# Final residual addition of the second feed-forward stage: last quarter of the last token tile moved to the tensor engine, with its semaphores, scratch diagonal and output store

A Trainium2 kernel in raw Bass, reviewed for correctness before it was run.

## The reference

~~~python
import jax, jax.numpy as jnp
from jax import lax
import numpy as np
D_MODEL = 2048
BATCH = 1
SEQ = 256
DEPTH = 1
MLA_HEADS = 8
MLA_Q_RANK = 512
MLA_KV_RANK = 256
MLA_NOPE_DIM = 128
MLA_ROPE_DIM = 64
MLA_V_DIM = 128
MLA_QK_DIM = MLA_NOPE_DIM + MLA_ROPE_DIM
MLA_Q_BLOCK = 128
MOBA_HEADS = 8
MOBA_HEAD_DIM = 128
MOBA_BLOCK = 256
MOBA_TOPK = 3
MOBA_Q_CHUNK = 32
MLA_WIDTH = MLA_HEADS * MLA_V_DIM
MOBA_WIDTH = MOBA_HEADS * MOBA_HEAD_DIM
MIX_WIDTH = MLA_WIDTH + MOBA_WIDTH
IN_SPLITS = (MLA_Q_RANK, MLA_KV_RANK, MLA_ROPE_DIM, MOBA_WIDTH, MOBA_WIDTH, MOBA_WIDTH)
IN_PROJ_DIM = sum(IN_SPLITS)
FFN_DIM = 5632
ROPE_THETA = 10000.0
NORM_EPS = 1e-6
NEG_INF = -1e30
kernel_name = "hymba_mla_moba_macaron_block"
def rms_norm(x, g):
    xf = x.astype(jnp.float32)
    y = xf * lax.rsqrt(jnp.mean(xf * xf, axis=-1, keepdims=True) + NORM_EPS)
    return (y * g.astype(jnp.float32)).astype(x.dtype)
def rope_tables(seq, dim):
    inv = 1.0 / (ROPE_THETA ** (jnp.arange(0, dim, 2, dtype=jnp.float32) / dim))
    ang = jnp.arange(seq, dtype=jnp.float32)[:, None] * inv[None, :]
    return jnp.cos(ang), jnp.sin(ang)
def apply_rope(x, cos, sin):
    half = x.shape[-1] // 2
    x1, x2 = x[..., :half], x[..., half:]
    c = cos.astype(x.dtype)
    s = sin.astype(x.dtype)
    return jnp.concatenate([x1 * c - x2 * s, x2 * c + x1 * s], axis=-1)
def swiglu(x, w_gate, w_up, w_down):
    return (jax.nn.silu(x @ w_gate) * (x @ w_up)) @ w_down
def mla_attention(c_q, c_kv, k_rope_raw, g_q, g_kv, w_uq, w_ukv):
    B, S, _ = c_q.shape
    H = MLA_HEADS
    q = (rms_norm(c_q, g_q) @ w_uq).reshape(B, S, H, MLA_QK_DIM).transpose(0, 2, 1, 3)
    kv = (rms_norm(c_kv, g_kv) @ w_ukv).reshape(B, S, H, MLA_NOPE_DIM + MLA_V_DIM).transpose(0, 2, 1, 3)
    q_nope, q_pe = q[..., :MLA_NOPE_DIM], q[..., MLA_NOPE_DIM:]
    k_nope, v = kv[..., :MLA_NOPE_DIM], kv[..., MLA_NOPE_DIM:]
    cos, sin = rope_tables(S, MLA_ROPE_DIM)
    q_pe = apply_rope(q_pe, cos, sin)
    k_pe = apply_rope(k_rope_raw[:, None], cos, sin)
    q = jnp.concatenate([q_nope, q_pe], axis=-1)
    k = jnp.concatenate([k_nope, jnp.broadcast_to(k_pe, (B, H, S, MLA_ROPE_DIM))], axis=-1)
    scale = MLA_QK_DIM ** -0.5
    nq = S // MLA_Q_BLOCK
    qb = q.reshape(B, H, nq, MLA_Q_BLOCK, MLA_QK_DIM).transpose(2, 0, 1, 3, 4)
    key_pos = jnp.arange(S)
    def block(args):
        qi, i = args
        s = jnp.einsum('bhqd,bhkd->bhqk', qi, k).astype(jnp.float32) * scale
        qpos = i * MLA_Q_BLOCK + jnp.arange(MLA_Q_BLOCK)
        s = jnp.where(key_pos[None, :] <= qpos[:, None], s, NEG_INF)
        p = jax.nn.softmax(s, axis=-1).astype(v.dtype)
        return jnp.einsum('bhqk,bhkd->bhqd', p, v)
    out = lax.map(block, (qb, jnp.arange(nq)))
    return out.transpose(1, 0, 3, 2, 4).reshape(B, S, H * MLA_V_DIM)
def moba_attention(q, k, v):
    B, S, _ = q.shape
    H, D, L = MOBA_HEADS, MOBA_HEAD_DIM, MOBA_BLOCK
    q = q.reshape(B, S, H, D).transpose(0, 2, 1, 3)
    k = k.reshape(B, S, H, D).transpose(0, 2, 1, 3)
    v = v.reshape(B, S, H, D).transpose(0, 2, 1, 3)
    cos, sin = rope_tables(S, D)
    q = apply_rope(q, cos, sin)
    k = apply_rope(k, cos, sin)
    nb = -(-S // L)
    pad = nb * L - S
    kp = jnp.pad(k, ((0, 0), (0, 0), (0, pad), (0, 0)))
    vp = jnp.pad(v, ((0, 0), (0, 0), (0, pad), (0, 0)))
    kb = kp.reshape(B, H, nb, L, D)
    vb = vp.reshape(B, H, nb, L, D)
    k_mean = jnp.mean(kb.astype(jnp.float32), axis=3)
    gate = jnp.einsum('bhsd,bhnd->bhsn', q.astype(jnp.float32), k_mean)
    q_blk = jnp.arange(S) // L
    past = jnp.arange(nb)[None, :] < q_blk[:, None]
    gate = jnp.where(past, gate, NEG_INF)
    n_sel = max(1, min(MOBA_TOPK, nb - 1))
    _, sel = lax.top_k(gate, n_sel)
    sel_valid = jnp.arange(n_sel)[None, :] < q_blk[:, None]
    gather = jax.vmap(jax.vmap(lambda blocks, idx: blocks[idx]))
    scale = D ** -0.5
    nc = S // MOBA_Q_CHUNK
    def chunk(c):
        t0 = c * MOBA_Q_CHUNK
        qc = lax.dynamic_slice_in_dim(q, t0, MOBA_Q_CHUNK, axis=2)
        idx = lax.dynamic_slice_in_dim(sel, t0, MOBA_Q_CHUNK, axis=2)
        valid = lax.dynamic_slice_in_dim(sel_valid, t0, MOBA_Q_CHUNK, axis=0)
        kg = gather(kb, idx)
        vg = gather(vb, idx)
        own0 = (t0 // L) * L
        k_own = lax.dynamic_slice_in_dim(kp, own0, L, axis=2)
        v_own = lax.dynamic_slice_in_dim(vp, own0, L, axis=2)
        s_sel = jnp.einsum('bhqd,bhqkld->bhqkl', qc, kg).astype(jnp.float32) * scale
        s_sel = jnp.where(valid[None, None, :, :, None], s_sel, NEG_INF)
        s_sel = s_sel.reshape(B, H, MOBA_Q_CHUNK, n_sel * L)
        s_own = jnp.einsum('bhqd,bhld->bhql', qc, k_own).astype(jnp.float32) * scale
        qpos = t0 + jnp.arange(MOBA_Q_CHUNK)
        kpos = own0 + jnp.arange(L)
        s_own = jnp.where(kpos[None, :] <= qpos[:, None], s_own, NEG_INF)
        p = jax.nn.softmax(jnp.concatenate([s_sel, s_own], axis=-1), axis=-1).astype(v.dtype)
        p_sel = p[..., :n_sel * L].reshape(B, H, MOBA_Q_CHUNK, n_sel, L)
        p_own = p[..., n_sel * L:]
        return (jnp.einsum('bhqkl,bhqkld->bhqd', p_sel, vg)
                + jnp.einsum('bhql,bhld->bhqd', p_own, v_own))
    out = lax.map(chunk, jnp.arange(nc))
    return out.transpose(1, 0, 3, 2, 4).reshape(B, S, H * D)
def setup_inputs(seed: int = 0) -> dict:
    key = jax.random.key(seed)
    ks = jax.random.split(key, 24)
    def w(k, fan_in, fan_out):
        return jax.random.normal(k, (DEPTH, fan_in, fan_out), jnp.float32) * fan_in ** -0.5
    def g(k, n):
        return 1.0 + 0.02 * jax.random.normal(k, (DEPTH, n), jnp.float32)
    return {
        "x": jax.random.normal(ks[0], (BATCH, SEQ, D_MODEL), jnp.float32),
        "ffn1_pre_g": g(ks[1], D_MODEL),
        "ffn1_w_gate": w(ks[2], D_MODEL, FFN_DIM),
        "ffn1_w_up": w(ks[3], D_MODEL, FFN_DIM),
        "ffn1_w_down": w(ks[4], FFN_DIM, D_MODEL),
        "ffn1_post_g": g(ks[5], D_MODEL),
        "mix_pre_g": g(ks[6], D_MODEL),
        "w_in": w(ks[7], D_MODEL, IN_PROJ_DIM),
        "mla_q_norm_g": g(ks[8], MLA_Q_RANK),
        "mla_kv_norm_g": g(ks[9], MLA_KV_RANK),
        "mla_w_uq": w(ks[10], MLA_Q_RANK, MLA_HEADS * MLA_QK_DIM),
        "mla_w_ukv": w(ks[11], MLA_KV_RANK, MLA_HEADS * (MLA_NOPE_DIM + MLA_V_DIM)),
        "mla_out_g": g(ks[12], MLA_WIDTH),
        "moba_out_g": g(ks[13], MOBA_WIDTH),
        "w_out": w(ks[14], MIX_WIDTH, D_MODEL),
        "mix_post_g": g(ks[15], D_MODEL),
        "ffn2_pre_g": g(ks[16], D_MODEL),
        "ffn2_w_gate": w(ks[17], D_MODEL, FFN_DIM),
        "ffn2_w_up": w(ks[18], D_MODEL, FFN_DIM),
        "ffn2_w_down": w(ks[19], FFN_DIM, D_MODEL),
        "ffn2_post_g": g(ks[20], D_MODEL),
    }
def reference(x, ffn1_pre_g, ffn1_w_gate, ffn1_w_up, ffn1_w_down, ffn1_post_g,
              mix_pre_g, w_in, mla_q_norm_g, mla_kv_norm_g, mla_w_uq, mla_w_ukv,
              mla_out_g, moba_out_g, w_out, mix_post_g,
              ffn2_pre_g, ffn2_w_gate, ffn2_w_up, ffn2_w_down, ffn2_post_g):
    cuts = list(np.cumsum(IN_SPLITS)[:-1])
    for l in range(DEPTH):
        h = swiglu(rms_norm(x, ffn1_pre_g[l]), ffn1_w_gate[l], ffn1_w_up[l], ffn1_w_down[l])
        x = x + 0.5 * rms_norm(h, ffn1_post_g[l])
        u = rms_norm(x, mix_pre_g[l])
        c_q, c_kv, k_rope, q_m, k_m, v_m = jnp.split(u @ w_in[l], cuts, axis=-1)
        a = mla_attention(c_q, c_kv, k_rope, mla_q_norm_g[l], mla_kv_norm_g[l],
                          mla_w_uq[l], mla_w_ukv[l])
        m = moba_attention(q_m, k_m, v_m)
        y = jnp.concatenate([rms_norm(a, mla_out_g[l]), rms_norm(m, moba_out_g[l])], axis=-1) @ w_out[l]
        x = x + rms_norm(y, mix_post_g[l])
        h = swiglu(rms_norm(x, ffn2_pre_g[l]), ffn2_w_gate[l], ffn2_w_up[l], ffn2_w_down[l])
        x = x + 0.5 * rms_norm(h, ffn2_post_g[l])
    return x
_drawn_inputs = setup_inputs
def setup_inputs(seed=0):
    import zlib
    import numpy as np
    out = dict(_drawn_inputs(seed))
    spreads = {}
    factors = {'ffn1_pre_g': 3.056,
     'ffn1_post_g': 4.423,
     'mla_q_norm_g': 6.387,
     'mla_kv_norm_g': 4.056,
     'mla_out_g': 22.667,
     'moba_out_g': 21.73,
     'mix_post_g': 10.629,
     'ffn2_pre_g': 19.875,
     'ffn2_post_g': 35.069}
    for name, (base, spread) in spreads.items():
        noise = np.random.default_rng([zlib.crc32(name.encode()), seed]).standard_normal(out[name].shape)
        drawn = base * np.exp(spread * noise) if base else spread * noise
        out[name] = __import__('jax').numpy.asarray(drawn.astype(out[name].dtype))
    for name, factor in factors.items():
        out[name] = (out[name] * factor).astype(out[name].dtype)
    return out
~~~

## The kernel before

This version passed the check below.

Parts that the change does not touch are left out, as marked.

~~~python
from collections import namedtuple
from contextlib import ExitStack
import numpy as np
import concourse.bass as bass
from concourse import mybir
P = 128
TILES = 2
TOKENS = P * TILES
D = 2048
DC = D // P
FFN = 5632
FB = 256
N_FB = FFN // FB
FC = FFN // P
HEADS = 8
HD = 128
ROPE = 64
Q_RANK, KV_RANK = 512, 256
QC, KVC = Q_RANK // P, KV_RANK // P
BANK = 512
RAW = 4
PIECE = 2048
WARM = 16
SCRATCH = 1024
ALIGN_PAD = 896
DENSE = 4
UNITS = (N_FB - DENSE) // 2
PAIRS, D_PAIRS = 5, 3
W_CHUNKS, D_CHUNKS = 2 * PAIRS, 2 * D_PAIRS
PLAIN_CHUNKS = (DC - W_CHUNKS) // 2
OPERAND, D_OPERAND, PLAIN_WIDTH = PAIRS * BANK, D_PAIRS * BANK, PLAIN_CHUNKS * BANK
EPS = 1e-6
MASKED = -1e30
MOBA_SCALE = float(HD) ** -0.5
MLA_SCALE = float(HD + ROPE) ** -0.5
IN_BLOCKS, UQ_BLOCKS, UKV_BLOCKS, OUT_BLOCKS = 8, 4, 4, 4
LAT = KV_RANK + ROPE
UQ_WIDTH = 2 * (HD + ROPE)
GU1 = 0
DOWN1 = GU1 + 4 * N_FB
DP = 32
IN = DOWN1 + DP
UQ = IN + 4 * IN_BLOCKS
UKV = UQ + UQ_BLOCKS
OUT = UKV + UKV_BLOCKS
GU2 = OUT + 4 * OUT_BLOCKS
DOWN2 = GU2 + 4 * N_FB
PIECES = DOWN2 + DP
HALF = DP // 2
B_GU1 = 0
B_IN = B_GU1 + N_FB
B_UQ = B_IN + IN_BLOCKS
B_UKV = B_UQ + UQ_BLOCKS
B_OUT = B_UKV + UKV_BLOCKS
B_GU2 = B_OUT
T_GU1 = 0
T_CQ = T_GU1 + N_FB
T_CKV = T_CQ + 1
T_QK = T_CKV + 1
T_UQ = T_QK + 4
T_UKV = T_UQ + UQ_BLOCKS
# ... lines 62 to 64 left out
G_Q, G_KV = 4 * DC, 4 * DC + QC
G_ROWS = 4 * DC + QC + KVC
VAR_STEPS, LAST_SUMS = 2 * (1 + 2 + 1 + 1 + 1 + 1 + 1 + OUT_BLOCKS + 1 + 1), 28
MOBA_TAB, MLA_TAB = 3 * HD // 2, 3 * ROPE // 2
(R_PRE1, R_POST1, R_PRE_MIX, R_Q, R_KV, R_MOBA, R_MLA, R_POST_MIX, R_PRE2, R_POST2) = range(10)
ALU = mybir.AluOpType
ACT = mybir.ActivationFunctionType
# ... lines 72 to 75 left out
PLAIN = 4
# ... lines 77 to 81 left out
FIRST, SECOND, LAST, TAIL = (Unit(n, n % 2 == 0) for n in (1, 2, UNITS, UNITS + 1))
LOOPS = (UNITS - 3) // 2
# ... lines 84 to 89 left out
L_A, L_B, L_C, L_D = range(PLAIN)
PLAIN_ROW = {L_D: 0, L_A: 1, L_B: 2, L_C: 3}
O_P3, O_P1, O_P7, O_P6, O_P2, O_P5, O_P4 = range(5, 12)
B_0, B_1, B_2, B_3 = range(12, 16)
MADE = {L_A: -1, L_B: 0, O_P2: 1, O_P6: 2, L_C: 3, O_P5: 4, O_P4: 5, L_D: 6}
USED = {L_A: 0, O_P2: 1, L_B: 2, O_P6: 3, L_C: 4, O_P5: 5, O_P4: 6, L_D: 7}
MADE_FIRST = {B_0: 0, B_1: 1, O_P2: 2, B_2: 3, O_P6: 4, O_P5: 5, B_3: 6, O_P4: 7, L_D: 8}
USED_FIRST = {B_0: 0, O_P2: 1, B_1: 2, O_P6: 3, B_2: 4, O_P5: 5, B_3: 6, O_P4: 7, L_D: 8}
MADE_TAIL = {L_A: -1, L_B: 0, L_C: 1}
USED_TAIL = {L_A: 0, L_B: 1, L_C: 2}
OP_COUNT = {O_P3: 1, O_P1: 2, O_P7: 3}
OP_TURN = {O_P3: 1, O_P1: 0, O_P2: 1, O_P7: 0, O_P6: 1, O_P5: 0, O_P4: 1}
A11, A21, A12, A22 = range(4)
S1, S2, S3, S4 = range(4)
FAR_BANK, X_BANK = 0, 5
R11, R12, R21, R22 = range(4)
D_ORDER = (O_P1, O_P3, O_P2, O_P7, O_P5, O_P6, O_P4)
D_GROUPS = 4
D_STEPS = len(D_ORDER) * D_GROUPS
D_HALF = D_STEPS // 2
QUAD_LOADS = UNITS + D_GROUPS
SIDE_A11, SIDE_SUMS, SIDE_REST = range(3)
QUAD_AT = {R22: 0, R11: 1, R21: 2, R12: 3}
DOWN_QUAD_AT = {R22: 0, R11: 1, R21: 2, R12: 3}
OP_RAW = {O_P1: R11, O_P3: R22, O_P7: R22, O_P6: R11, O_P5: R12, O_P2: R21, O_P4: R21}
DOWN_RAW = {O_P1: R11, O_P3: R22, O_P7: R22, O_P6: R11, O_P5: R12, O_P2: R21, O_P4: R21}
def build_layer(nc, x, xT_in, stream, paired, gains, post_gains, rope, out):
    ctx = ExitStack()
    with ctx:
        def sb(name, shape, dt=F32, stack=ctx):
            return stack.enter_context(nc.sbuf_tensor(name, shape, dt))
        def sem(name):
            return ctx.enter_context(nc.semaphore(name))
# ... lines 123 to 213 left out
        with ExitStack() as s:
            hid = sb("hid", [P, TILES, FB], F32, s)
        sb("end_pad", [P, 64])
        sumsq = sb("sumsq", [P, TILES, 4])
        var = sb("var", [P, 10, TILES])
        peak = sb("peak", [P, 2, TILES])
        shift = sb("shift", [P, 2, TILES])
        total = sb("total", [P, 2, TILES])
        rtotal = sb("rtotal", [P, 2, TILES])
        sb("hid_rest", [P, TILES * FB - 128])
        ident = sb("ident", [P, P])
        mask = sb("mask", [P, 2 * P])
        gain = sb("gain", [P, G_ROWS])
        rs = sb("rs", [P, 10, TILES])
        minus_half = sb("minus_half", [P, TILES])
        inv = sb("inv", [P, 2, TILES])
        first_root = sb("first_root", [P, 1])
        kept3 = raw[:, RAW, PLAIN_WIDTH:]
        rs_rows = raw[:, RAW, PLAIN_WIDTH:PLAIN_WIDTH + TOKENS].rearrange("p (t n) -> p t n", t=TILES)
        junk_mix = probs[:, 0, 0:256].bitcast(BF16)
        banks = ctx.enter_context(nc.psum_tensor("banks", [P, 8, BANK], F32))
        xT_landed = [sem(f"xT_landed{k}") for k in range(4)]
        rows_landed = [sem(f"rows_landed{t}") for t in range(TILES)]
        gains_landed = sem("gains_landed")
        tab_landed = sem("tab_landed")
        rows_spilled = sem("rows_spilled")
        gain_row_landed = sem("gain_row_landed")
        raw_landed = [sem(f"raw_landed{s}") for s in range(RAW)]
        stored = sem("stored")
        zeroed = sem("zeroed")
        consts_made = sem("consts_made")
        mask_cleared = sem("mask_cleared")
        hi_ready = sem("hi_ready")
        lo_ready = sem("lo_ready")
        mix_hi_half = sem("mix_hi_half")
        mix_lo_half = sem("mix_lo_half")
        hid_hi_ready = sem("hid_hi_ready")
# ... lines 251 to 292 left out
        hid_lo_ready = sem("hid_lo_ready")
        down_hi_ready = sem("down_hi_ready")
        down_lo_ready = sem("down_lo_ready")
        down_used = sem("down_used")
        down_sum_ready = sem("down_sum_ready")
        side_summed = sem("side_summed")
        side_hi_ready = sem("side_hi_ready")
        side_ready = sem("side_ready")
        end_kept = sem("end_kept")
        end_step = sem("end_step")
        end_added = sem("end_added")
        y_scaled = sem("y_scaled")
        last_bank_done = sem("last_bank_done")
        last_hid_ready = sem("last_hid_ready")
        last_hi_ready = sem("last_hi_ready")
        last_lo_ready = sem("last_lo_ready")
        last_var_ready = sem("last_var_ready")
        last_rs_ready = sem("last_rs_ready")
        scores_ready = sem("scores_ready")
        peaked = sem("peaked")
        shifted = sem("shifted")
        probs_ready = sem("probs_ready")
        probs_turned = sem("probs_turned")
        probs_kept = sem("probs_kept")
        head_ready = sem("head_ready")
        totalled = sem("totalled")
        head_out = sem("head_out")
        x_dram = x.rearrange("b (t p) d -> p (b t) d", p=P)
        out_dram = out.rearrange("b (t p) d -> p (b t) d", p=P)
        def cut(t, slot, chunks, width):
            return t[:, slot, 0:chunks * width].rearrange("p (c n) -> p c n", c=chunks)
        def result(block, t):
            return banks[:, 2 * (block % 2) + t, :]
        def tile_of(t):
            return slice(t * P, (t + 1) * P)
        def quarter(k):
            return slice(k * BANK, (k + 1) * BANK)
        def down_banks(half, t):
# ... lines 331 to 492 left out
        def _(sp):
# ... lines 494 to 581 left out
            def load_rows_again(stage, t):
                kept_rows = x_dram if stage == DOWN1 else out_dram
                sp.dma_start(rows[:, t, :], kept_rows[:, t, :]).then_inc(rows_landed[t], 16)
            def load_down_stage(stage, gain_row_use):
                sp.wait_ge(lo_ready, stage + 1)
# ... lines 587 to 633 left out
            def load_gain_row(n, uses):
                sp.wait_ge(y_scaled, uses)
                sp.dma_start(gain_row[:, :], post_gains[n, :].partition_broadcast(P)).then_inc(gain_row_landed, 16)
            def load_tokens(first, end, landed):
# ... lines 638 to 651 left out
            for t in range(TILES):
                sp.dma_start(rows[:, t, :], x_dram[:, t, :]).then_inc(rows_landed[t], 16)
            for n in range(RAW + 1, 3 * RAW):
                load(piece(n))
            load_units(GU1)
            load_down_stage(DOWN1, 0)
            load_mix_first()
            for n in range(4, 8):
                load(piece(IN + n), 4 * LAT)
            load_from(IN + 8, IN + 12)
            load_gain_row(1, 4)
            load_from(IN + 12, UQ)
            for n in range(UQ_BLOCKS):
                load(piece(UQ + n), QC * UQ_WIDTH)
            for n in range(UKV_BLOCKS):
                load(piece(UKV + n), KVC * BANK)
            load_from(OUT, GU2 + 3 * RAW)
            load_units(GU2)
            load_down_stage(DOWN2, 2)
            for t in range(TILES):
                for k in range(2):
                    cols = slice(k * D // 2, (k + 1) * D // 2)
                    sp.wait_ge(rows_ready, 24 + 2 * t + k + 1)
                    sp.dma_start(out_dram[:, t, cols], rows[:, t, cols]).then_inc(stored, 16)
            sp.wait_ge(stored, 16 * 2 * TILES)
        @block.gpsimd
        def _(pool):
            nc.gpsimd.memset(mask[:, :], 0.0).then_inc(mask_cleared, 1)
            nc.gpsimd.memset(ident[:, :], 0.0)
            nc.gpsimd.memset(minus_half[:, :], -0.5).then_inc(zeroed, 1)
            pool.wait_ge(zeroed, 1)
            nc.gpsimd.affine_select(out=ident[:, :], in_=ident[:, :], compare_op=ALU.not_equal, fill=1.0,
                                    base=0, pattern=[[-1, P]], channel_multiplier=1)
            nc.gpsimd.affine_select(out=mask[:, P:2 * P], in_=mask[:, P:2 * P], compare_op=ALU.is_ge,
                                    fill=MASKED, base=0, pattern=[[-1, P]], channel_multiplier=1)\
              .then_inc(consts_made, 1)
            nc.gpsimd.memset(first_root[:, :], 1.0).then_inc(root_cleared, 1)
            pool.wait_ge(root_cleared, 1)
            nc.gpsimd.tensor_tensor(first_root[:, :], first_root[:, :], minus_half[:, 0:1], ALU.pow)
            steps, sums = [0], [0]
            def step(ins):
                ins.then_inc(var_ready, 1)
                steps[0] += 1
                pool.wait_ge(var_ready, steps[0])
            def inverse_rms(job, parts, width, factor, col=0):
                c = factor ** -2
                for n in range(parts):
                    for t in range(TILES):
                        sums[0] += 1
                        pool.wait_ge(squared, sums[0])
                        one = slice(t, t + 1)
                        if n == 0:
# ... lines 704 to 737 left out
            for t in range(TILES):
                nc.gpsimd.dma_start(out_dram[:, t, :], rows[:, t, :]).then_inc(rows_spilled, 16)
            inverse_rms(R_PRE2, 1, D, 1.0)
            add_all_quads(GU2)
            inverse_rms(R_POST2, 1, D, 0.5)
            for t in range(TILES):
                pool.wait_ge(last_var_ready, 2 * t + 2)
                nc.gpsimd.tensor_tensor(rs[:, R_POST2, t:t + 1], var[:, R_POST2, t:t + 1],
                                        minus_half[:, t:t + 1], ALU.pow).then_inc(last_rs_ready, 1)
        @block.scalar
        def _(act):
# ... lines 749 to 758 left out
            def turn_high(turn, k, chunks=range(4)):
# ... lines 760 to 765 left out
                for j in chunks:
                    c = 4 * k + j
                    nc.scalar.activation(act_split(turn, c)[0], turned_chunk(turn, c), ACT.Copy,
                                         scale=gain[:, DC * turn + c:DC * turn + c + 1]).then_inc(act_hi_ready, 1)
            def turn_high_tile(turn, t, k):
                act.wait_ge(quad_turned, quads_turned(turn, k, t))
                for j in range(4):
                    c = 4 * k + j
                    nc.scalar.activation(act_hi[:, c, tile_of(t)], turned_tile(k, j), ACT.Copy,
                                         scale=gain[:, DC * turn + c:DC * turn + c + 1]).then_inc(act_hi_ready, 1)
            def border_high(first, turn, square_tile):
                square_tile(0)
# ... lines 778 to 787 left out
            def square(of, scratch, tile, col):
                if squares[0]:
                    act.wait_ge(squared, squares[0])
                nc.scalar.activation(scratch, of, ACT.Square, accum_out=sumsq[:, tile, col:col + 1])\
                  .then_inc(squared, 1)
                squares[0] += 1
            def gate(stage, b, parity):
# ... lines 795 to 797 left out
                for t in range(TILES):
                    nc.scalar.activation(silu[:, t, :], result(parity, t)[:, 0:FB], ACT.Silu,
                                         scale=rs[:, job, t:t + 1]).then_inc(silu_ready, 1)
            def plain_high(stage, v, k):
                if k == L_A and v.u is SECOND.u:
# ... lines 803 to 815 left out
                act.wait_ge(piece_used, free)
                nc.scalar.activation(cut(w_hi, turn, PLAIN_CHUNKS, BANK), plain_raw(k), ACT.Copy).then_inc(hi_ready, 1)
            def ahead_high(stage, n):
                act.wait_ge(ahead_landed[n], 16 * (ffn(stage) + 1))
                act.wait_ge(piece_used, stage + 4 * (DENSE - 1) + n - 1 if n < 2 else used(stage, FIRST, B_0 + n - 2))
                nc.scalar.activation(w_hi[:, n % 2, :], ahead[:, n, :], ACT.Copy).then_inc(hi_ready, 1)
            def operand_high(stage, v, op, before=None):
                if op in (O_P3, O_P1, O_P2):
# ... lines 824 to 862 left out
            def gate_at(stage, b, bank, done):
# ... lines 864 to 866 left out
                for t in range(TILES):
                    nc.scalar.activation(silu[:, t, :], banks[:, bank + t, 0:FB], ACT.Silu,
                                         scale=rs[:, job, t:t + 1]).then_inc(silu_ready, 1)
            def gate_near(stage, v, at):
                gate_at(stage, near_block(v), near_bank(v), used(stage, at, L_A))
            def gate_far(stage, v, at):
                gate_at(stage, far_block(v), FAR_BANK, used(stage, at, L_C))
            def first_unit(stage):
# ... lines 875 to 892 left out
                keep_hidden(stage, DENSE - 1)
            def unit(stage, v, last=False):
                behind, before = unit_behind(v), FIRST if v is SECOND else unit_before(v)
                plain_high(stage, v, L_B)
# ... lines 897 to 919 left out
            def high_part(n, first, end, done):
                pc = piece(n)
                cols = slice(first * BANK, end * BANK)
                nc.scalar.activation(w_hi[:, pc.split, cols], raw[:, n, cols], ACT.Copy).then_inc(done, 1)
            def gate_up(stage, turn):
                if turn == 0:
# ... lines 926 to 954 left out
                for t in range(TILES):
                    if turn == 0:
                        act.wait_ge(rows_landed[t], 16)
                    square(rows[:, t, :], junk[:, :], t, 0)
                    if turn and t == 0:
# ... lines 960 to 967 left out
                act.wait_ge(norm_step, 5 * ffn(stage) + 5)
                nc.scalar.copy(pair_hi[:, :, :, :], normed_sum[:, :, :, :]).then_inc(pair_hi_ready, 1)
                take_high(piece(stage + 9))
                gate(stage, 1, 1)
                nc.scalar.copy(a11_hi[:, :, :], normed[:, :, A11, :]).then_inc(pair_hi_ready, 1)
                take_high(piece(stage + 10))
                operand_high(stage, FIRST, O_P3)
# ... lines 975 to 989 left out
            def take_high_down(pc):
                act.wait_ge(plain_landed[pc.split], 16 * (pc.fills + 1))
                act.wait_ge(piece_used, pc.index - 1)
                nc.scalar.activation(w_hi[:, pc.split, :], raw[:, pc.slot, :], ACT.Copy).then_inc(hi_ready, 1)
            def take_high_halves(pc):
                act.wait_ge(plain_landed[pc.split], 16 * (pc.fills + 1))
# ... lines 996 to 1000 left out
            def hid_high_down(pc, n):
                if n:
                    act.wait_ge(piece_used, pc.index - 1)
                c = down_chunks(n)
                nc.scalar.copy(hid_split[:, pc.split, 0], hidT[:, c:c + 2, :]).then_inc(hid_hi_ready, 1)
            def down_operand_high(gu_stage, stage, n):
                group, op = down_group(n), D_ORDER[n % len(D_ORDER)]
# ... lines 1008 to 1013 left out
                else:
                    act.wait_ge(down_sum_ready, down_sum(stage, group, {O_P7: 1, O_P5: 2, O_P6: 3, O_P4: 4}[op]))
                nc.scalar.activation(op_split_at(0), down_raw(op), ACT.Copy).then_inc(down_hi_ready, 1)
            def side_high(stage, group, k):
                if group == 0:
# ... lines 1019 to 1028 left out
            def keep_end(stage, half):
                act.wait_ge(end_added, 4 * (2 * down(stage) + half))
                act.wait_ge(down_used, down_step(stage, D_HALF * half + len(D_ORDER)))
                nc.scalar.copy(end_part(1), banks[:, down_bank(D_HALF * half), :]).then_inc(end_kept, 1)
            def square_down(stage, half, t):
                done = (half + 1) * HALF
                if t == 0:
                    act.wait_ge(tile0_done, done + (DP + OUT_BLOCKS if stage == DOWN2 else 0))
                else:
                    act.wait_ge(piece_used, stage + done)
                b = down_banks(half, t)
                square(banks[:, b:b + 2, :].rearrange("p b n -> p (b n)"), junk[:, 0:D // 2], t, half)
            def take_high_last(pc):
                act.wait_ge(piece_used, pc.index - 1)
                nc.scalar.copy(hid_split[:, pc.split, 0], hidT[:, FC - 2:FC, :]).then_inc(last_hid_ready, 1)
                act.wait_ge(plain_landed[pc.split], 16 * (pc.fills + 1))
                for j in range(2):
                    cols = slice(j * D // 2, (j + 1) * D // 2)
                    nc.scalar.activation(w_hi[:, pc.split, cols], raw[:, pc.slot, cols], ACT.Copy)                      .then_inc(last_hi_ready, 1)
            def square_last():
                for t in range(TILES):
                    for n in range(2):
                        act.wait_ge(last_bank_done, 2 * t + n + 1)
                        square(banks[:, down_banks(1, t) + n, :], junk[:, 0:BANK], t, 1 + n)
            def take_pair_down(stage, n):
                take_high_down(down_piece_of(stage, n))
                hid_high_down(down_piece_of(stage, n), n)
            def down_proj(gu_stage, stage):
                down_operand_high(gu_stage, stage, 0)
                hid_high_down(down_piece_of(stage, 0), 0)
                act.wait_ge(lo_ready, made(gu_stage, TAIL, L_C))
                take_high_halves(down_piece_of(stage, 0))
                keep_hidden(gu_stage, N_FB - 2)
                gate_far(gu_stage, LAST, TAIL)
                side_high(stage, 0, SIDE_A11)
                take_pair_down(stage, 1)
                side_high(stage, 0, SIDE_SUMS)
                for n in range(1, D_STEPS + 1):
                    half, i = (n - 1) // D_HALF, (n - 1) % D_HALF
                    ahead = HALF * half + i + 2
                    pc = down_piece_of(stage, ahead)
                    last = stage == DOWN2 and ahead == DP - 1
                    if stage == DOWN1 and n == D_STEPS - 1:
# ... lines 1072 to 1102 left out
            def latent_high(first, chunks, bank, g):
                for c in range(chunks):
                    nc.scalar.activation(lat_hi[:, first + c, :],
                                         banks[:, bank + c // 2, (c % 2) * TOKENS:(c % 2 + 1) * TOKENS],
                                         ACT.Copy, scale=gain[:, g + c:g + c + 1]).then_inc(lat_hi_ready, 1)
            def square_latent(tiles_taken, cols, col):
                act.wait_ge(taken, tiles_taken)
# ... lines 1110 to 1124 left out
            def mix_in():
# ... lines 1126 to 1141 left out
                latent_high(QC, KVC, 6, G_KV)
                nc.scalar.copy(k2pT[:, :, :], banks[:, 7, :].rearrange("p (v n) -> p v n", v=2)).then_inc(kept, 1)
                with act.Fori(0, 2) as n:
                    for e in range(2):
# ... lines 1146 to 1178 left out
            def exponentials(u):
# ... lines 1180 to 1187 left out
                nc.scalar.activation(probs[:, a, P:], masked[:, a, P:], ACT.Exp, bias=shift[:, a, 1:2],
                                     scale=scale, accum_out=total[:, a, 1:2]).then_inc(probs_ready, 1)
            def keep_probs(u):
                a = u % 2
                act.wait_ge(probs_turned, u + 1)
                if u >= 2:
                    act.wait_ge(head_ready, u - 1)
                nc.scalar.copy(probsT[:, a, :], banks[:, a, 0:3 * P]).then_inc(probs_kept, 1)
            def square_heads(half, t):
                act.wait_ge(head_out, (half + 1) * HEADS)
# ... lines 1198 to 1238 left out
                    take_high(piece(OUT + 4 * n + 2))
                    take_high(piece(OUT + 4 * n + 3))
            act.dma_start(gain[:, :], gains).then_inc(gains_landed, 16)
            gate_up(GU1, 0)
            down_proj(GU1, DOWN1)
            take_high(piece(IN + 1))
            border_high(IN, 1, lambda t: square_down(DOWN1, 1, t))
            mix_in()
            latent_up()
            attention()
            mix_out()
            take_high(piece(GU2))
            take_high(piece(GU2 + 1))
            border_high(GU2, 3, lambda t: square_out(OUT_BLOCKS - 1, t))
            gate_up(GU2, 3)
            down_proj(GU2, DOWN2)
            take_high_last(down_piece_of(DOWN2, DP - 1))
            square_last()
        @block.vector
        def _(dve):
            def take_low(pc, width=PIECE):
                dve.wait_ge(hi_ready, made_at(pc.index))
                if isinstance(pc.index, int) and pc.index == IN:
                    dve.wait_ge(hid_lo_ready, 28)
                elif isinstance(pc.index, int) and pc.index == IN + 1:
                    dve.wait_ge(down_used, D_STEPS)
                hi, lo = split_of(pc)
                nc.vector.tensor_tensor(lo[:, 0:width], raw_of(pc)[:, 0:width], hi[:, 0:width], ALU.subtract)\
                  .then_inc(lo_ready, 1)
            def turn_low_tile(turn, t, k):
                dve.wait_ge(act_hi_ready, act_count(turn, k, 3, t))
                for j in range(4):
                    c = 4 * k + j
                    nc.vector.scalar_tensor_tensor(
                        out=act_lo[:, c, tile_of(t)], in0=turned_tile(k, j),
                        scalar=gain[:, DC * turn + c:DC * turn + c + 1], in1=act_hi[:, c, tile_of(t)], op0=ALU.mult,
                        op1=ALU.subtract).then_inc(act_ready, 1)
# ... lines 1276 to 1285 left out
            def multiply_hidden(stage, b, bank):
# ... lines 1287 to 1289 left out
                for t in range(TILES):
                    dve.wait_ge(silu_ready, b * 2 + (2 * before + t + 1))
                    nc.vector.scalar_tensor_tensor(
                        out=hid[:, t, :], in0=banks[:, bank + t, FB:], scalar=rs[:, job, t:t + 1],
                        in1=silu[:, t, :], op0=ALU.mult, op1=ALU.mult).then_inc(taken, 1)
            def plain_low(stage, v, k):
                turn = plain_turn(k)
# ... lines 1297 to 1331 left out
            def first_unit(stage):
# ... lines 1333 to 1349 left out
                operand_low(stage, SECOND, O_P1)
            def unit(stage, v, last=False):
                behind, before = unit_behind(v), FIRST if v is SECOND else unit_before(v)
                plain_low(stage, v, L_B)
# ... lines 1354 to 1371 left out
            def spread_rs(stage):
# ... lines 1373 to 1376 left out
                ins.then_inc(rs_spread, 1)
                nc.vector.reciprocal(inv[:, 0, :], rs[:, job, :]).then_inc(inv_ready, 1)
                dve.wait_ge(inv_ready, 2 * ffn(stage) + 1)
                nc.vector.tensor_scalar(inv[:, 1, :], inv[:, 0, :], -1.0, None, ALU.mult).then_inc(inv_ready, 1)
# ... lines 1381 to 1418 left out
            def add_residual(job, turn, scale_tile, following):
                def add(k, t):
                    if k == 0:
                        dve.wait_ge(rows_landed[t], 16 * 2)
                        dve.wait_ge(rs_ready, rs_of(job, t))
                    dve.wait_ge(y_scaled, scaled_parts[job] - 2 if k < 2 else scaled_parts[job] - 1 + t)
                    nc.vector.scalar_tensor_tensor(
                        out=rows[:, t, quarter(k)], in0=scaled[:, t, quarter(k)], scalar=rs[:, job, t:t + 1],
                        in1=rows[:, t, quarter(k)], op0=ALU.mult, op1=ALU.add).then_inc(rows_ready, 1)
                if turn == 1:
                    take_low(piece(following + 1))
# ... lines 1430 to 1464 left out
                dve.wait_ge(last_hid_ready, 1)
                nc.vector.tensor_tensor(hid_split[:, pc.split, 1], hidT[:, FC - 2:FC, :],
                                        hid_split[:, pc.split, 0], ALU.subtract)
                for j in range(2):
                    cols = slice(j * D // 2, (j + 1) * D // 2)
                    dve.wait_ge(last_hi_ready, j + 1)
                    nc.vector.tensor_tensor(w_lo[:, pc.split, cols], raw[:, pc.slot, cols], w_hi[:, pc.split, cols],
                                            ALU.subtract).then_inc(last_lo_ready, 1)
            def finish():
                def add_part(t, n):
                    dve.wait_ge(squared, LAST_SUMS + 2 * t + n + 1)
                    if n:
                        dve.wait_ge(last_var_ready, 2 * t + 1)
                    nc.vector.tensor_scalar(var[:, R_POST2, t:t + 1], sumsq[:, t, 1 + n:2 + n], 4.0 / D,
                                            var[:, R_POST2, t:t + 1], ALU.mult, ALU.add).then_inc(last_var_ready, 1)
                    nc.vector.tensor_tensor(scaled[:, t, quarter(2 + n)], banks[:, down_banks(1, t) + n, :],
                                            gain_row[:, quarter(2 + n)], ALU.mult).then_inc(y_scaled, 1)
                def add_half(t, k):
                    cols = slice(k * D // 2, (k + 1) * D // 2)
                    nc.vector.scalar_tensor_tensor(
                        out=rows[:, t, cols], in0=scaled[:, t, cols], scalar=rs[:, R_POST2, t:t + 1],
                        in1=rows[:, t, cols], op0=ALU.mult, op1=ALU.add).then_inc(rows_ready, 1)
                dve.wait_ge(var_ready, VAR_STEPS)
                for t in range(TILES):
                    for n in range(2):
                        add_part(t, n)
                    dve.wait_ge(last_rs_ready, t + 1)
                    dve.wait_ge(y_scaled, 8 + 2 * OUT_BLOCKS + 2 * t)
                    dve.wait_ge(rows_landed[t], 16 * 3)
                    for k in range(2):
                        add_half(t, k)
            def gate_up(stage):
                if stage == GU2:
                    join_split(stage)
                take_low(piece(stage + 4))
                if stage == GU1:
                    join_split(stage)
# ... lines 1502 to 1628 left out
            def scale_down(half, sums_before, t):
                cols = slice(half * D // 2, (half + 1) * D // 2)
                if half:
                    dve.wait_ge(end_added, 8)
                dve.wait_ge(squared, sums_before + t + 1)
                b = down_banks(half, t)
                nc.vector.tensor_tensor(scaled[:, t, cols], banks[:, b:b + 2, :].rearrange("p b n -> p (b n)"),
                                        gain_row[:, cols], ALU.mult).then_inc(y_scaled, 1)
            def down_proj(gu_stage, stage, sums_before, gain_loads):
                dve.wait_ge(piece_used, used(gu_stage, LAST, O_P5))
# ... lines 1639 to 1731 left out
            def scale_latent(b, width, at):
                dve.wait_ge(piece_used, IN + 4 * (b + 1))
                for t in range(TILES):
                    nc.vector.tensor_scalar(lat[:, t, at:at + width], result(b, t)[:, 0:width],
                                            rs[:, R_PRE_MIX, t:t + 1], None, ALU.mult).then_inc(taken, 1)
            def latent_low(first, chunks, bank, g):
                for c in range(chunks):
# ... lines 1739 to 1745 left out
            def scale_v1(n, parity):
                dve.wait_ge(piece_used, IN + 4 * (7 + n))
                for t in range(TILES):
                    nc.vector.tensor_scalar(v1[:, t, quarter(n)], result(parity, t),
                                            rs[:, R_PRE_MIX, t:t + 1], None, ALU.mult).then_inc(taken, 1)
            def mix_in():
                take_low(piece(IN + 4), 4 * LAT)
# ... lines 1753 to 1806 left out
            def split_kv2(j):
                dve.wait_ge(turned, T_UKV + max(j - 1, 0))
                dve.wait_ge(piece_used, UKV + j + 1)
                for t in range(TILES):
# ... lines 1811 to 1813 left out
                    nc.vector.tensor_scalar(v2[:, t, 2 * j * HD:(2 * j + 2) * HD].rearrange("p (h n) -> p h n", h=2),
                                            of[:, :, HD:], rs[:, R_KV, t:t + 1], None, ALU.mult).then_inc(taken, 1)
            def latent_up():
                uq_width = QC * 2 * (HD + ROPE)
# ... lines 1818 to 1927 left out
            def scale_out(n, t):
                dve.wait_ge(squared, 16 + 2 * n + t + 1)
                nc.vector.tensor_tensor(scaled[:, t, quarter(n)], result(n, t), gain_row[:, quarter(n)],
                                        ALU.mult).then_inc(y_scaled, 1)
            def low_part(n, first, end, done):
                pc = piece(n)
# ... lines 1934 to 1976 left out
        def _(pe):
            def three_passes(out_ap, hi, lo, rhs_hi, rhs_lo, start, stop, chain=False):
                nc.tensor.matmul(out_ap, hi, rhs_hi, start=start, stop=False, skip_group_check=chain)
                nc.tensor.matmul(out_ap, hi, rhs_lo, start=False, stop=False, skip_group_check=chain)
# ... lines 1981 to 2222 left out
            def down_product(gu_stage, stage, n):
# ... lines 2224 to 2228 left out
                if fresh and half and op in (O_P1, O_P5):
                    pe.wait_ge(y_scaled, (4 + 2 * OUT_BLOCKS if stage == DOWN2 else 0) + (1 if op == O_P1 else 2))
                if fresh and not half and op == O_P6:
                    pe.wait_ge(kept, (K_GU1 if gu_stage == GU1 else K_GU2) + N_FB)
# ... lines 2233 to 2288 left out
                pe.wait_ge(hid_lo_ready, 2 * DP - 1)
                pe.wait_ge(lo_ready, before.index + 1)
                pe.wait_ge(end_added, 14)
                for n in range(2):
                    for j in range(2):
                        passes(before, 0, n, j)
                for j in range(2):
                    pe.wait_ge(last_lo_ready, j + 1)
                    for n in range(2):
                        mm = passes(last, 0, n, j)
                        if j == 1:
                            mm.then_inc(last_bank_done, 1)
                pe.wait_ge(end_added, 16)
                for n in range(2):
                    for pc in (before, last):
                        for j in range(2):
                            mm = passes(pc, 1, n, j)
                    mm.then_inc(last_bank_done, 1)
            def turn_latent(first, chunks, bank, col, count):
                pe.wait_ge(taken, count)
                for c in range(chunks):
                    for t in range(TILES):
                        mm = nc.tensor.transpose(banks[:, bank + c // 2, (c % 2) * TOKENS + t * P:
                                                       (c % 2) * TOKENS + (t + 1) * P],
                                                 lat[:, t, col + c * P:col + (c + 1) * P], ident[:, :])
                return mm
            def turn_qk(j):
                pe.wait_ge(taken, j * 2 + (2 * (B_IN + 2) + 2))
                pe.wait_ge(kept, K_QK + j)
                for t in range(TILES):
                    for h in range(4):
                        mm = nc.tensor.transpose(banks[:, 4 + t, tile_of(h)], turn_in[:, t, tile_of(h)], ident[:, :])
                mm.then_inc(turned, 1)
            def mix_in():
                first_block(IN, B_IN, 1)
                for i in range(4):
                    dense_piece(piece(IN + 4 + i), i, B_IN + 1, 1, LAT)
# ... lines 2326 to 2420 left out
            def weigh_values(u):
# ... lines 2422 to 2430 left out
                nc.tensor.matmul(banks[:, 4 + a, P:2 * P], probsT[:, a, 2 * P:], values[:, 1, cols],
                                 start=False, stop=True).then_inc(head_ready, 1)
            def attention():
                for u in range(3, 2 * HEADS + 3):
# ... lines 2435 to 2490 left out
            def mix_out():
# ... lines 2492 to 2497 left out
                for n in range(1, OUT_BLOCKS):
                    for i in range(4):
                        if i == 0 and n >= 2:
                            pe.wait_ge(squared, 16 + 2 * (n - 1))
                            pe.wait_ge(y_scaled, 4 + 2 * (n - 1))
                        if n < OUT_BLOCKS - 1 or i < 2:
                            out_piece(piece(OUT + 4 * n + i), i, n)
# ... lines 2505 to 2569 left out
def kernel(**inputs):
# ... lines 2571 to 2587 left out
    args = [nc.dram_tensor(f"in_{n}", a.shape, F32, kind="ExternalInput").ap() for n, a in arrays.items()]
    args.append(nc.dram_tensor("out_rows", (1, TOKENS, D), F32, kind="ExternalOutput").ap())
# ... lines 2590 to 2593 left out
~~~

## The change

The change shortens the tail of the kernel by taking one quarter of the last tile's residual addition off the vector engine. The tensor engine forms `ident.T @ rows` plus `diag(rs) @ scaled` in PSUM bank 0, so the residual is loaded early and only the scaled part waits for the final statistic. The scalar engine builds the diagonal in the idle `silu` buffer and copies the sum back to `rows`. The last store then waits for that copy as well as for the vector engine's quarter.

~~~diff
--- before.py
+++ after.py
@@ -228,8 +228,10 @@
         minus_half = sb("minus_half", [P, TILES])
         inv = sb("inv", [P, 2, TILES])
         first_root = sb("first_root", [P, 1])
         kept3 = raw[:, RAW, PLAIN_WIDTH:]
+        diagonal = silu[:, 0, 0:P]
+        LAST_TILE = TILES - 1
         rs_rows = raw[:, RAW, PLAIN_WIDTH:PLAIN_WIDTH + TOKENS].rearrange("p (t n) -> p t n", t=TILES)
         junk_mix = probs[:, 0, 0:256].bitcast(BF16)
         banks = ctx.enter_context(nc.psum_tensor("banks", [P, 8, BANK], F32))
         xT_landed = [sem(f"xT_landed{k}") for k in range(4)]
@@ -307,8 +309,11 @@
         last_hi_ready = sem("last_hi_ready")
         last_lo_ready = sem("last_lo_ready")
         last_var_ready = sem("last_var_ready")
         last_rs_ready = sem("last_rs_ready")
+        diagonal_ready = sem("diagonal_ready")
+        quarter_summed = sem("quarter_summed")
+        quarter_kept = sem("quarter_kept")
         scores_ready = sem("scores_ready")
         peaked = sem("peaked")
         shifted = sem("shifted")
         probs_ready = sem("probs_ready")
@@ -671,8 +676,10 @@
             for t in range(TILES):
                 for k in range(2):
                     cols = slice(k * D // 2, (k + 1) * D // 2)
                     sp.wait_ge(rows_ready, 24 + 2 * t + k + 1)
+                    if t == LAST_TILE and k:
+                        sp.wait_ge(quarter_kept, 1)
                     sp.dma_start(out_dram[:, t, cols], rows[:, t, cols]).then_inc(stored, 16)
             sp.wait_ge(stored, 16 * 2 * TILES)
         @block.gpsimd
         def _(pool):
@@ -1049,8 +1056,14 @@
                 for t in range(TILES):
                     for n in range(2):
                         act.wait_ge(last_bank_done, 2 * t + n + 1)
                         square(banks[:, down_banks(1, t) + n, :], junk[:, 0:BANK], t, 1 + n)
+            def sum_last_quarter():
+                act.wait_ge(last_rs_ready, TILES)
+                nc.scalar.activation(diagonal, ident[:, :], ACT.Copy, scale=rs[:, R_POST2, LAST_TILE:LAST_TILE + 1])\
+                  .then_inc(diagonal_ready, 1)
+                act.wait_ge(quarter_summed, 1)
+                nc.scalar.copy(rows[:, LAST_TILE, quarter(3)], banks[:, 0, :]).then_inc(quarter_kept, 1)
             def take_pair_down(stage, n):
                 take_high_down(down_piece_of(stage, n))
                 hid_high_down(down_piece_of(stage, n), n)
             def down_proj(gu_stage, stage):
@@ -1253,8 +1266,9 @@
             gate_up(GU2, 3)
             down_proj(GU2, DOWN2)
             take_high_last(down_piece_of(DOWN2, DP - 1))
             square_last()
+            sum_last_quarter()
         @block.vector
         def _(dve):
             def take_low(pc, width=PIECE):
                 dve.wait_ge(hi_ready, made_at(pc.index))
@@ -1479,9 +1493,9 @@
                                             var[:, R_POST2, t:t + 1], ALU.mult, ALU.add).then_inc(last_var_ready, 1)
                     nc.vector.tensor_tensor(scaled[:, t, quarter(2 + n)], banks[:, down_banks(1, t) + n, :],
                                             gain_row[:, quarter(2 + n)], ALU.mult).then_inc(y_scaled, 1)
                 def add_half(t, k):
-                    cols = slice(k * D // 2, (k + 1) * D // 2)
+                    cols = quarter(2) if t == LAST_TILE and k else slice(k * D // 2, (k + 1) * D // 2)
                     nc.vector.scalar_tensor_tensor(
                         out=rows[:, t, cols], in0=scaled[:, t, cols], scalar=rs[:, R_POST2, t:t + 1],
                         in1=rows[:, t, cols], op0=ALU.mult, op1=ALU.add).then_inc(rows_ready, 1)
                 dve.wait_ge(var_ready, VAR_STEPS)
@@ -2303,8 +2317,15 @@
                     for pc in (before, last):
                         for j in range(2):
                             mm = passes(pc, 1, n, j)
                     mm.then_inc(last_bank_done, 1)
+                pe.wait_ge(rows_landed[LAST_TILE], 16 * 3)
+                pe.wait_ge(squared, LAST_SUMS)
+                nc.tensor.matmul(banks[:, 0, :], ident[:, :], rows[:, LAST_TILE, quarter(3)], start=True, stop=False)
+                pe.wait_ge(y_scaled, 8 + 2 * OUT_BLOCKS + 2 * TILES)
+                pe.wait_ge(diagonal_ready, 1)
+                nc.tensor.matmul(banks[:, 0, :], diagonal, scaled[:, LAST_TILE, quarter(3)], start=False, stop=True)\
+                  .then_inc(quarter_summed, 1)
             def turn_latent(first, chunks, bank, col, count):
                 pe.wait_ge(taken, count)
                 for c in range(chunks):
                     for t in range(TILES):
~~~

## The check

The check is the build for the chip, then a run in the instruction-level simulator with its race detector on. The run must end, and the outputs must be finite and agree with the reference within bounds. The ways it can end:

A. it passes
B. a data race: two accesses to the same memory (SBUF, PSUM or DRAM) that nothing orders, a PSUM bank conflict among them
C. a semaphore race: a wait that different increments can meet, or an increment or clear that is not ordered with a wait and can change what the wait sees
D. deadlock or hang: instructions wait on each other for ever, whether the build finds the cycle, the simulator stops, or the run times out
E. NaN or inf turns up in an output or on the way
F. wrong values: finite, but they differ from the reference by more than the check allows
G. a read of memory that was never written or still holds another tile's data, or an access out of bounds
H. the build refuses the kernel: no space, an operand or instruction that the hardware rules do not allow, or a check of the builder such as low-precision accumulation
I. the chip stops the program with an error

## The review, before the run

**Counts on `y_scaled` (least trusted).** The new tensor-engine code waits `pe.wait_ge(y_scaled, 8 + 2 * OUT_BLOCKS + 2 * TILES)`. With `OUT_BLOCKS = 4` and `TILES = 2` that is 20. The increments visible in the code are these:
- `scale_down` in DOWN1 adds one per half and tile, which makes 4. `load_gain_row(1, 4)` agrees.
- `scale_out` adds one per block and tile, which makes 8 and brings the total to 12. The wait `y_scaled, 4 + 2 * (n - 1)` in `mix_out` agrees.
- Half 0 of DOWN2 adds 2, which brings the total to 14. The tensor engine's `(4 + 2 * OUT_BLOCKS ...) + (1 if op == O_P1 else 2)` waits for 13 and 14.
- Half 1 of DOWN2 is taken by `finish`, where `add_part` runs for two tiles and two banks. That makes 4 more, so the total is 18.

The vector engine's own wait confirms the base. After both parts of tile t it waits for `8 + 2 * OUT_BLOCKS + 2 * t`, which is 16 and then 18. This wait must cover the `scaled` write just issued, since it precedes the read in `add_half`. So the count is 16 after tile 0 and 18 after tile 1.

The tensor engine needs the count after tile `LAST_TILE`, which is 18. It asks for 20, and nothing after `add_part` increments `y_scaled`. The only escape would be two increments in omitted lines. In that case the vector engine's wait for 16 would already hold before tile 0's parts, and the version before would have read `scaled` unordered.

**Consequence.** The second matmul never issues, so `quarter_summed` stays at 0. The scalar engine stops at `act.wait_ge(quarter_summed, 1)` and `quarter_kept` stays at 0. The sync engine then stops at `sp.wait_ge(quarter_kept, 1)` before the final store.

**Bank 0.** The first matmul writes it after `squared` reaches 28. That is all sums up to half 0 of DOWN2, since the final four are counted from `LAST_SUMS + 1`. Half 0's vector reads precede `y_scaled` 14, which half 1's products already waited for. The tensor engine also passes `end_added` 16 before this point. Whether bank 0 lies outside `down_banks(1, t)` is in omitted lines. An overlap would be a race with `square_last` or `add_part`, so it is a smaller suspicion.

**`rows`.** The tensor engine waits for `rows_landed[LAST_TILE]` at 48, the third load and the same value the vector engine uses. The vector engine now writes only `quarter(2)` of that half. The scalar copy into `quarter(3)` follows the matmul that read it, through `quarter_summed`. These accesses are disjoint or ordered.

**`diagonal` in `silu`.** The last gate's values are consumed by `multiply_hidden` long before the tail. `last_rs_ready` at 2 orders the scale operand: the Pool engine increments it once per tile, attached to the power that writes `rs`. `diagonal_ready` orders the matmul's read. `ident` has been in use since the start.

**Store.** `rows_ready` still gets one increment per `add_half`, so the base of 24 and the four waits are unchanged. `quarter_kept` covers the missing quarter.

**Shapes and numerics.** The stationary operand is 128×128 and the output is 512 fp32 columns, exactly one bank as the Trainium skill's PSUM page requires. `start=True` and then `start=False` on the same columns form a proper accumulation group. The diagonal is symmetric, so the transposed stationary operand gives the right product. The factor 0.5 is already in `rs[:, R_POST2]`. The dtypes of `silu` and `scaled` are declared in omitted lines; fp32 is the likely choice.

Chances: A 4%, B 4%, C 1%, D 87%, E 0.5%, F 1.5%, G 1%, H 1%, I 0%.

Forecast: D

## The result

The version deadlocked.

~~~text
DeadlockException: Deadlock detected!
simulate(): machine quiescent with 6 timeline(s) still parked — deadlock:
  core 0 I-12735: parked on SemWait { wait: SyncWait { sync_type: semaphore, id: 184, ant_name: Some("y_scaled"), wait_mode: sem_ge_imm, wait_value: Some(20), wait_reg: None }, receive_overhead_ns: 12 }
  core 0 I-12739: parked on DeviceAcquire { device: Engine { engine: Activation, component: WAIT_STAGE }, role: OTHER, parts: DeviceParts { mask: 65535, mode: 0 } }
  core 0 I-12747: parked on SemWait { wait: SyncWait { sync_type: semaphore, id: 97, ant_name: Some("barrier_Pool_Activation_PE_DVE_SP_release"), wait_mode: sem_ge_imm, wait_value: Some(1), wait_reg: None }, receive_overhead_ns: 11 }
  core 0 I-12751: parked on SemWait { wait: SyncWait { sync_type: semaphore, id: 96, ant_name: Some("barrier_Pool_Activation_PE_DVE_SP_gather"), wait_mode: sem_ge_imm, wait_value: Some(4), wait_reg: None }, receive_overhead_ns: 8 }
  core 0 I-3362: parked on SemWait { wait: SyncWait { sync_type: semaphore, id: 192, ant_name: Some("quarter_summed"), wait_mode: sem_ge_imm, wait_value: Some(1), wait_reg: None }, receive_overhead_ns: 8 }
  core 0 I-921: parked on SemWait { wait: SyncWait { sync_type: semaphore, id: 193, ant_name: Some("quarter_kept"), wait_mode: sem_ge_imm, wait_value: Some(1), wait_reg: None }, receive_overhead_ns: 0 }
  The program has branches, so an instruction said to be still to come may never run.
  Core 0: PE is stuck at I-12735 (EventSemaphore, just before kernel.py:2326): y_scaled (Sem184) is 18 and must be >= 20. Everything found on this core that adds to it has run; DVE I-5579 (TensorTensor, kernel.py:1494) is the last in program order.
  Core 0: PL is stuck at I-12751 (EventSemaphore, just after kernel.py:752): barrier_Pool_Activation_PE_DVE_SP_gather (Sem96) is 1 and must be >= 4. SP I-12748 (Drain, just after kernel.py:682) would add 1, but comes 2 instructions after I-921, where SP is stuck; 2 more instructions would add to it.
  Core 0: ACT is stuck at I-3362 (TensorCopy, kernel.py:1065): quarter_summed (Sem192) is 0 and must be >= 1. PE I-12736 (Matmult, kernel.py:2326) would add 1, but comes 1 instruction after I-12735, where PE is stuck.
  Core 0: SP is stuck at I-921 (DMACopy, kernel.py:682): quarter_kept (Sem193) is 0 and must be >= 1. ACT I-3362 (TensorCopy, kernel.py:1065) would add 1, but ACT is stuck at it.
[cut]
~~~

## The repair

A later version passed the same check. Against the failing version:

~~~diff
--- before.py
+++ after.py
@@ -2315,19 +2315,19 @@
                 pe.wait_ge(end_added, 16)
                 for n in range(2):
                     for pc in (before, last):
                         for j in range(2):
                             mm = passes(pc, 1, n, j)
                     mm.then_inc(last_bank_done, 1)
                 pe.wait_ge(rows_landed[LAST_TILE], 16 * 3)
                 pe.wait_ge(squared, LAST_SUMS)
                 nc.tensor.matmul(banks[:, 0, :], ident[:, :], rows[:, LAST_TILE, quarter(3)], start=True, stop=False)
-                pe.wait_ge(y_scaled, 8 + 2 * OUT_BLOCKS + 2 * TILES)
+                pe.wait_ge(y_scaled, 8 + 2 * OUT_BLOCKS + 2 * LAST_TILE)
                 pe.wait_ge(diagonal_ready, 1)
                 nc.tensor.matmul(banks[:, 0, :], diagonal, scaled[:, LAST_TILE, quarter(3)], start=False, stop=True)\
                   .then_inc(quarter_summed, 1)
             def turn_latent(first, chunks, bank, col, count):
                 pe.wait_ge(taken, count)
                 for c in range(chunks):
                     for t in range(TILES):
                         mm = nc.tensor.transpose(banks[:, bank + c // 2, (c % 2) * TOKENS + t * P:
                                                        (c % 2) * TOKENS + (t + 1) * P],
~~~

## Why

**The fault.** The new tensor-engine code waits for a value of `y_scaled` that the program never produces:

`pe.wait_ge(y_scaled, 8 + 2 * OUT_BLOCKS + 2 * TILES)`

With `OUT_BLOCKS = 4` and `TILES = 2` this asks for 20.

**The count.** `y_scaled` rises by one per vector-engine scaling:
- `scale_down` in DOWN1 runs for two halves and two tiles, which gives 4.
- `scale_out` runs for four blocks and two tiles, which brings the total to 12.
- The first half of DOWN2 adds 2, which brings it to 14.
- `finish` calls `add_part` for two tiles and two parts, which brings it to 18.

Nothing increments it after that. The tool confirms both the value and the end of the supply: `y_scaled (Sem184) is 18 and must be >= 20. Everything found on this core that adds to it has run`. The last adder it names is at `kernel.py:1494`, a TensorTensor on the vector engine, which matches the `scaled` write in `add_part`.

**Where the 20 departs from the neighbouring line.** `finish` waits for `8 + 2 * OUT_BLOCKS + 2 * t`. At t = 0 the value is 16 and at t = 1 it is 18. Its base of 16 already contains the two parts of tile 0, so the multiplier is the index of the tile. The new line uses the number of tiles instead, which names one tile too many.

**The chain.** In code order, the tensor engine's wait for 20 comes before the matmul that carries `.then_inc(quarter_summed, 1)`. On the scalar engine, `act.wait_ge(quarter_summed, 1)` comes before the copy that increments `quarter_kept`. On the sync engine, `sp.wait_ge(quarter_kept, 1)` comes before the last store.

The tensor engine therefore stops on a count that cannot come, the scalar engine waits for the tensor engine, and the sync engine waits for the scalar engine. This is a chain with an unmeetable wait at its head, not a cycle. The vector engine finished its scaling and is no part of it.

The Pool engine's entry is a consequence. It waits at the closing barrier with a gather count of 1 against 4, and the sync engine's contribution lies behind its stuck store.

**The repair.** One line changes: `2 * TILES` becomes `2 * LAST_TILE`, so the wait is for 8 + 8 + 2 = 18. The total of 18 is reached only when every increment has run, including the one attached to the write of `scaled[:, LAST_TILE, quarter(3)]` that the second matmul reads. The new value still orders that read after its producer, so the repair cures the fault and does not merely loosen the wait. The rest of the change, including the diagonal, bank 0, the scalar copy and the extra wait before the store, stands as it was. The repaired version passed the same check with the race detector on.

**Not settled.** The tool message is cut, and no line of it explains the scalar engine's second parked entry or the barrier release. Neither is needed to explain the deadlock.

## On a chip

The fault would hang a chip as well: the wait is on a semaphore that no remaining instruction raises, and the last store sits behind it. The Trainium skill's "Debugging Trainium Hangs" lists unsatisfiable semaphore waits among the causes of kernel hangs. No run on a chip is shown.

## The review in hindsight

The forecast was right, and the named cause is the one the tool reports. The deciding step was adding up every increment of `y_scaled` to 18, using older waits on the same semaphore as checkpoints (4 in `load_gain_row`, the pattern in `mix_out`, 13 and 14 in the tensor engine's own half-1 products). It then compared the new wait with the vector engine's `8 + 2 * OUT_BLOCKS + 2 * t`.

The possibility of two increments in omitted lines that run before `finish` was answered by argument: in that case the wait for 16 would already hold before tile 0's parts, and the version that passed would have been unordered. That argument does not reach omitted lines that run after `finish`; the tool's statement that everything found that adds to `y_scaled` had run settles those. The predicted chain, from the tensor engine to `quarter_summed`, `quarter_kept` and the final store, appears in the tool output in that order.

The suspicion about bank 0 overlapping `down_banks(1, t)` was left open because the lines are not printed. The repaired version keeps bank 0 and passes with the race detector on, so it was not a fault.

## What to carry to other kernels

When a new consumer waits on an existing counting semaphore, add up all increments to the end of the program and check that the threshold does not exceed the total. Compare it with an existing wait for the same data: a formula written per tile index t becomes one tile too high when the tile count is substituted for the last index. When correcting such a threshold, confirm that the lower value still cannot be reached without an increment that shows the write being read complete.
